# A change to a kernel

A Trainium2 kernel in raw Bass. Each change is traced through the code before it is run; then its result is given, and at the end why.

## The inputs

From the reference program:

~~~python
D_MODEL = 1024
BATCH = 1
SEQ = 512
DEPTH = 2
HEAD_DIM = 64
D_MIX = D_MODEL
N_META = 16
BLOCK = 128
PAD = BLOCK - N_META
ROPE_THETA = 500000.0
ROPE_DIM = HEAD_DIM // 4
NEG = -1e30
DSA_HEADS = 4
IDX_HEADS = 4
IDX_DIM = 64
TOPK_MAX = 256
FOX_HEADS = 4
GLA_HEADS = 4
GLA_DK = 64
GLA_DV = 128
GLA_RANK = 16
GLA_TAU = 16.0
GLA_CHUNK = 64
D_FF = ((8 * D_MODEL + 3 * 256 - 1) // (3 * 256)) * 256
IN_SPLITS = (
    DSA_HEADS * HEAD_DIM, HEAD_DIM, HEAD_DIM,
    IDX_HEADS * IDX_DIM, IDX_HEADS, IDX_DIM,
    FOX_HEADS * HEAD_DIM, FOX_HEADS * HEAD_DIM, FOX_HEADS * HEAD_DIM, FOX_HEADS,
    GLA_HEADS * GLA_DK, GLA_HEADS * GLA_DK, GLA_HEADS * GLA_DV, GLA_HEADS * GLA_DV, GLA_RANK,
)
N_IN = sum(IN_SPLITS)
kernel_name = 'hybrid_dsa_fox_gla_block'
_drawn_inputs = setup_inputs
def setup_inputs(seed: int = 0) -> dict:
    key = jax.random.key(seed)
    ks = jax.random.split(key, 16)
    f32 = jnp.float32
    def normal(k, shape, scale):
        return jax.random.normal(k, shape, f32) * scale
    def gain(k, shape):
        return 1.0 + 0.02 * jax.random.normal(k, shape, f32)
    return {
        'x': normal(ks[0], (BATCH, SEQ, D_MODEL), 1.0),
        'meta_tokens': normal(ks[1], (N_META, D_MODEL), 1.0),
        'attn_norm': gain(ks[2], (DEPTH, D_MODEL)),
        'w_in': normal(ks[3], (DEPTH, D_MODEL, N_IN), D_MODEL ** -0.5),
        'dsa_q_norm': gain(ks[4], (DEPTH, HEAD_DIM)),
        'dsa_k_norm': gain(ks[5], (DEPTH, HEAD_DIM)),
        'fox_q_norm': gain(ks[6], (DEPTH, HEAD_DIM)),
        'fox_k_norm': gain(ks[7], (DEPTH, HEAD_DIM)),
        'fox_f_bias': 2.0 + normal(ks[8], (DEPTH, FOX_HEADS), 0.1),
        'gla_gate_w2': normal(ks[9], (DEPTH, GLA_RANK, GLA_HEADS * GLA_DK), GLA_RANK ** -0.5),
        'gla_gate_b': normal(ks[10], (DEPTH, GLA_HEADS * GLA_DK), 0.1),
        'gla_out_norm': gain(ks[11], (DEPTH, GLA_DV)),
        'w_out': normal(ks[12], (DEPTH, D_MIX, D_MODEL), D_MIX ** -0.5),
        'ffn_norm': gain(ks[13], (DEPTH, D_MODEL)),
        'w_gate_up': normal(ks[14], (DEPTH, D_MODEL, 2 * D_FF), D_MODEL ** -0.5),
        'w_down': normal(ks[15], (DEPTH, D_FF, D_MODEL), D_FF ** -0.5),
    }
def setup_inputs(seed=0):
    import zlib
    import numpy as np
    out = dict(_drawn_inputs(seed))
    spreads = {}
    factors = {'dsa_q_norm': 8.0,
     'dsa_k_norm': 8.0,
     'fox_q_norm': 8.0,
     'fox_k_norm': 8.0,
     'gla_out_norm': 4.125}
    for name, (base, spread) in spreads.items():
        noise = np.random.default_rng([zlib.crc32(name.encode()), seed]).standard_normal(out[name].shape)
        drawn = base * np.exp(spread * noise) if base else spread * noise
        out[name] = jnp.asarray(drawn.astype(out[name].dtype))
    for name, factor in factors.items():
        out[name] = (out[name] * factor).astype(out[name].dtype)
    return out
~~~

## The kernel

This version passes the check below. Parts that the changes do not touch are left out, as marked.

~~~python
from contextlib import ExitStack
import numpy as np
import concourse.bass as bass
from concourse import mybir
F32 = mybir.dt.float32
F32R = mybir.dt.float32r
BF16 = mybir.dt.bfloat16
I32 = mybir.dt.int32
ALU = mybir.AluOpType
ACT = mybir.ActivationFunctionType
AX = mybir.AxisListType
DEPTH, D, SEQ, META = 2, 1024, 512, 16
NB = 5
BLK = -(-(META + SEQ) // NB)
N = -(-NB * BLK // 4) * 4
HALF = N // 2
NT = META + SEQ
CUT = NT // 2
QB = 128
NQ = 1 + SEQ // QB
KT = D // 128
# ... lines 22 to 28 left out
DKIK, IQ, SMALL, DQ, FQ, FK, FV, GQ, GK, GV, GG = 0, 1, 3, 4, 6, 8, 10, 12, 14, 16, 20
N_PROJ, N_OUT, N_GU, N_DN = 24, KT, 2, 3 * KT
UNITS = N_PROJ + N_OUT + N_GU + N_DN
# ... lines 32 to 44 left out
ACC_FFN = 2 + N_OUT + 1
EARLY_HID = 7
ROW_DV, ROW_LR, ROW_FF, ROW_IW = 0, 64, 96, 100
P_ATT, P_FFN, P_DQ, P_DK, P_FQ, P_FK, P_GO, P_GB, P_FB, P_W2 = 0, 8, 16, 17, 18, 19, 20, 21, 23, 24
P_NEXT = P_W2 + 256
N_PAR = P_NEXT + KT
C_ID, C_ONE, C_BLK, C_ROT, C_COS, C_SIN = 0, 128, 256, 384, 512, 512 + N
# ... lines 52 to 61 left out
PLACES = (IQ, IQ + 1, SMALL, FV, GV, GV + 1, GV + 2, GV + 3, DQ, DQ + 1, FQ, FQ + 1, GG, GG + 1, GG + 2, GG + 3,
# ... lines 63 to 70 left out
    return slice(0, QB if i else META)
PE, ACTE, DVEE, POOLE, DMAE = "PE", "ACT", "DVE", "POOL", "DMA"
ENGINES = (PE, ACTE, DVEE, POOLE, DMAE)
PIECES = 3
QUERY_UNITS = (DQ, DQ + 1, IQ, IQ + 1, FQ, FQ + 1, GQ, GQ + 1, GG, GG + 1, GG + 2, GG + 3)
def proj_halves(l):
# ... lines 77 to 82 stand in the diff
    return slice(hf * CUT, (hf + 1) * CUT)
ATTENDED = [[(g, i) for g, i in ATTEND_ORDER if i or l < DEPTH - 1] for l in range(DEPTH)]
HEADS = [[(g, i, h) for g, i in ATTENDED[l] for h in range(4)] for l in range(DEPTH)]
TURNED = [[(g, i, h) for g, i, h in HEADS[l] if i] for l in range(DEPTH)]
NORM_ORDER = [DKIK, DQ, DQ + 1, FQ, FQ + 1, FK, FK + 1] + [GV + h for h in range(4)]
SPLIT_SQUARES = (FQ, FQ + 1, FK, FK + 1, GV, GV + 1, GV + 2, GV + 3)
ROPED = ((DKIK, IQ, IQ + 1), (DQ, DQ + 1))
# ... lines 90 to 95 stand in the diff
MASKS = 12
CLEARED = {"clear_fox": 5, "clear_even": 8, "clear_gla_even": 9, "clear_gla_odd": 10}
def square_step(k):
    return ("square_parts" if k in SPLIT_SQUARES else "square", k)
def chains_of_steps(l):
    choose = []
# ... lines 102 to 104 left out
    return {
        "proj": [("proj", k, hf, p) for k, hf in proj_halves(l) for p in range(PIECES)],
        "prenorm": [("prenorm", 0)],
        "square": [square_step(k) for k in NORM_ORDER],
# ... lines 109 to 116 left out
        "turn_tile": [("turn_tile", k) for k in (SMALL, FV, FV + 1, GV, GV + 1, GV + 2, GV + 3)],
# ... lines 118 to 139 left out
PROJ_AT = [{s: n for n, s in enumerate(proj_halves(l))} for l in range(DEPTH)]
AUX_KINDS = ("prenorm", "norm", "rope", "turn_tile", "gate", "index", "logits", "turn", "meta_turn", "turn_k", "gla_att", "gla_out",
             "gla_kv", "back")
WIDE_KINDS = ("prenorm", "norm", "rope", "turn_tile", "gate", "turn_k", "gla_att", "gla_out")
# ... lines 144 to 146 left out
class Places:
    def __init__(self):
        self.last, self.begun = {}, [0] * RING
    def take(self, job, at):
        width = width_of(job)
        before = {}
        for b in range(at, at + width):
            if b in self.last:
                first, n = self.last[b]
                before[first] = max(n, before.get(first, 0))
        self.begun[at] += 1
        for b in range(at, at + width):
# ... lines 159 to 171 stand in the diff
     DMAE: "AEEAEAGAAEAEAGAAAAAAAAAAAAAAAAA"},
    {PE: "AAAAAABAAADAAAAAAAAAFLAAAAADAAMMAMADAMMAMAFMMAAADMMAAAAADAAAAADAAAAAAXXXAAAYYXAAMMaAMADMAAAAALLAAAXA"
        "PAAPAAAAZYZYXXAZYXAAAaAAAAAZYXbALAZYXZAAYXZYXZbYXAAMAaARRALMAPPALAAAAAALASTSARATRASTSdRATZYXTZYXZAYX"
        "ZYbXdADadZZAYYXADXZYZbXAYXZYXaZYXZDZYAYXdbXZYXZaZYYdXZbXYdZXYaZXYZXZYXYbDZYZYZaZdbfdffff",
     ACTE: "BACADAALPACIIHIDHMMAMCIDAMCMMAMMDMMCIIAJDCIIOADCJAXXXYYJXMaMMADMJALLAPXAPPYYXYXXAaAYPLYXYXYYKXXMaXAL"
          "MPPALALTUTATeTYUXYTAXYCYeXXDeaCYYUDYXXAYXCaYYXXDXYYUXYXaeYYeXXYeXAaXYYXCVXYYXDYVYVaVee",
     DVEE: "AAADAAAFPAIIHIADMHMMIADMNMAMFMMANDAIINANDNAIINAODAXXXNANXMMMMANNNNDANNNNNANNNANXNANNANNXXPXAPAPAPcXA"
# ... lines 179 to 189 left out
ON = {
    "prenorm": (PE, ACTE), "square": (ACTE,), "square_parts": (ACTE, POOLE), "norm": (PE, ACTE, DVEE),
    "gather": (DMAE,), "rope": (PE, DVEE), "spread": (DMAE,), "split_k": (ACTE, DVEE),
# ... lines 193 to 205 left out
    _, k, hf, p = step
# ... lines 207 to 229 left out
PARTS = [(slice(0, CUT), slice(CUT, NT))] * (DEPTH - 1) + [(slice(META, META + SEQ),)]
TOKEN_HALVES = [(slice(0, CUT), slice(CUT, NT))] * (DEPTH - 1) + [(slice(META, META + SEQ // 2), slice(META + SEQ // 2, META + SEQ))]
HALF_WIDTH = [CUT] * (DEPTH - 1) + [SEQ // 2]
class LayerSems:
    def __init__(self, sem, l):
# ... lines 235 to 279 left out
        self.acc_free = sem(f"acc_free_of{l}")
# ... lines 281 to 308 left out
def hybrid_block(nc, hT, weights, groups, params, consts, out):
    with ExitStack() as ctx:
        def sb(name, shape, dt=F32, scope=ctx):
            return scope.enter_context(nc.sbuf_tensor(name, shape, dt))
        def sem(name):
            return ctx.enter_context(nc.semaphore(name))
# ... lines 315 to 322 left out
        raw = sb("raw", [128, 2, KT, 128])
        whi = sb("whi", [128, 2, KT, 128], F32R)
        wlo = sb("wlo", [128, 2, KT, 128], F32R)
# ... lines 326 to 333 left out
        with ExitStack() as rounded_ones:
            sb("before_ones", [128, C_ONE], F32, rounded_ones)
            ones_r = sb("ones_r", [128, C_ROT - C_ONE], F32R, rounded_ones)
        cst = sb("cst", [128, N_CST])
        par_all = sb("par_all", [128, DEPTH, N_PAR])
# ... lines 339 to 342 left out
        sqb = sb("sqb", [128, 2, N])
        with ExitStack() as split_sums:
            sum_parts = sb("sum_parts", [128, 2, N], F32R, split_sums)
        rnb = sb("rnb", [128, 2, N])
        rstd = sb("rstd", [128, NT])
# ... lines 348 to 385 left out
        with ExitStack() as ffn:
# ... lines 387 to 389 left out
            with ExitStack() as form_sums:
                sb("before_forms", [128, 4, BLOCK], F32, form_sums)
                odd_x = sb("odd_x", [128, NT], F32, form_sums)
            with ExitStack() as form_sums:
                sb("before_sums", [128, 4, BLOCK], F32, form_sums)
                sb("beside_odd_x", [128, NT], F32, form_sums)
                form_sum = sb("form_sum", [128, 4, CUT], F32, form_sums)
            with ExitStack() as odd_groups:
# ... lines 398 to 403 left out
                s0 = sb("s0", [128, CUT], F32, odd_groups)
            hhi = sb("hhi", [128, MF, NT], F32R, ffn)
            fhi = sb("fhi", [128, PAIRS, 4, CUT], F32R, ffn)
            flo = sb("flo", [128, PAIRS, 4, CUT], F32R, ffn)
        ps = ctx.enter_context(nc.psum_tensor("ps", [128, 8 * 512], F32))
        gain_loaded = sem("gain_loaded")
        par_rest = sem("par_rest")
# ... lines 411 to 418 stand in the diff
        half_done = sem("half_done")
        xhi_ready = sem("xhi_ready")
        ones_rounded = sem("ones_rounded")
        x_ready = sem("x_ready")
        h_done = sem("h_done")
        stored = sem("stored")
        layer = [LayerSems(sem, l) for l in range(DEPTH)]
# ... lines 426 to 428 left out
        def bank(b, n, rows=slice(0, 128)):
            return ps[rows, b * 512:b * 512 + n]
# ... lines 431 to 436 left out
        def wide(l, b):
            return two_banks(b, CUT) if len(PARTS[l]) == 2 else bank(b, SEQ)
# ... lines 439 to 457 left out
        def place(k):
            return PLACES.index(k)
        def pair(k):
            return slice(place(k), place(k) + 2)
        def gla_q(hd):
            return place((GQ if hd % 2 else FK) + hd // 2)
        def split_q(n):
# ... lines 465 to 470 stand in the diff
            if n % 2:
                return raw4[:, 0], hi_a, sums_a, sums_lo_a, lo_raw_a
            return raw4[:, 1], hi_b, sums_b, sums_lo_b, lo_raw_b
        def group_banks(n):
            v = 4 * (n % 2)
# ... lines 476 to 481 left out
        def _(sp):
            def load_unit(n, b):
                sp.wait_ge(split_done, n + 1)
                sp.dma_start(raw[:, b].rearrange("p k n -> p (k n)"), weights[n]).then_inc(raw_loaded[b], 16)
            def load_h(k):
                sp.dma_start(h[:, k], hT[k * 128:(k + 1) * 128, :]).then_inc(h_loaded[k], 16)
            load_h(0)
            load_unit(0, 0)
            sp.dma_start(cst[:, 0:C_BLK], consts[:, 0:C_BLK]).then_inc(ones_loaded, 16)
# ... lines 491 to 494 left out
            sp.dma_start(par_all[:, 0, P_FFN:], params[0, :, P_FFN:]).then_inc(par_rest, 16)
            for l in range(1, DEPTH):
                sp.dma_start(par_all[:, l], params[l]).then_inc(par_rest, 16)
            for b in range(2):
                load_unit(2 + b, b)
            for l in range(DEPTH):
                ev, g0 = layer[l], l * GROUPS_7
                def proj(k, hf, p):
# ... lines 503 to 525 left out
                def load_group(n):
                    if n == 1:
                        sp.wait_ge(ev.acc_free, 2 + 1)
# ... lines 529 to 547 left out
            for k in range(KT):
                sp.wait_ge(layer[-1].acc_free, ACC_FFN + k + 1)
# ... lines 550 to 553 left out
            sp.wait_ge(layer[-1].acc_free, ACC_FFN + KT + 1)
# ... lines 555 to 557 left out
        def _(pool):
            pool.sem_inc(split_done, 2)
            def split_unit(n, b):
                pool.wait_ge(hi_done, n + 1)
                nc.gpsimd.tensor_tensor(wlo[:, b], raw[:, b], whi[:, b].bitcast(F32),
                                        ALU.subtract).then_inc(split_done, 1)
            for l in range(DEPTH):
                ev, g0 = layer[l], l * GROUPS_7
                split, zeroed = [2 + l * UNITS], [0]
                def proj(k, hf, p):
# ... lines 568 to 576 left out
                def masks():
                    if l:
                        pool.wait_ge(half_done, 4 + 2 * l * UNITS)
                    pool.wait_ge(cst_loaded, 16)
                    pool.wait_ge(split_done, 2 + split[0])
                    nc.gpsimd.memset(lr_parts[:].bitcast(F32), 0.0).then_inc(ev.masks_ready, 1)
                    nc.gpsimd.memset(causal16[:, 0:NT - QB], 0.0).then_inc(ev.masks_ready, 1)
                    pool.wait_ge(ev.masks_ready, 2)
                    nc.gpsimd.tensor_copy(causal16[:, NT - QB:], cols(C_CAU, QB)).then_inc(ev.masks_ready, 1)
# ... lines 586 to 599 left out
                def clear_fox():
                    pool.wait_ge(split_done, 2 + split[0])
# ... lines 602 to 606 left out
                def spread_sums():
                    pool.wait_ge(split_done, 2 + split[0])
# ... lines 609 to 614 left out
                def clear_even():
                    pool.wait_ge(split_done, 2 + split[0])
# ... lines 617 to 620 left out
                def clear_gla_even():
                    pool.wait_ge(split_done, 2 + split[0])
                    pool.wait_ge(ev.parted, 6)
                    cleared(nc.gpsimd.memset(feat[64:128, pair(FK)], 0.0))
                def clear_gla_odd():
                    pool.wait_ge(split_done, 2 + split[0])
                    pool.wait_ge(ev.even_q_ready, 1)
                    cleared(nc.gpsimd.memset(feat[0:64, pair(GQ)], 0.0))
                def square(k):
                    pool.wait_ge(ev.sq_whole, SPLIT_SQUARES.index(k) + 1)
                    pool.wait_ge(ev.sq_ready, SQUARES[k] + 1)
# ... lines 632 to 640 stand in the diff
                    split_unit(l * UNITS + n, n % 2)
        @block.tensor
        def _(pe):
            pe.sem_inc(half_done, 4)
            for l in range(DEPTH):
                ev, par, g0 = layer[l], par_all[:, l], l * GROUPS_7
                ident, ones = cols(C_ID, 128), cols(C_ONE, 128)
                def job_begin(job):
                    p, _, before = AUX[l][job]
                    for q, n in before:
                        pe.wait_ge(ev.job_taken[q], n)
                    return 4 + p, ev.job_done[p]
# ... lines 653 to 655 left out
                def high_pass(n, b, bank_no, cut, x, ks, first=False):
                    for k in ks:
                        for t in range(2):
                            nc.tensor.matmul(bank(bank_no, cut.stop - cut.start), whi[:, b, k % KT], x(k)[t][:, cut],
                                             start=(first and k == ks[0] and t == 0), stop=False)
                def low_pass(n, b, bank_no, cut, x, ks, last=False):
                    for k in ks:
                        ins = nc.tensor.matmul(bank(bank_no, cut.stop - cut.start), wlo[:, b, k % KT], x(k)[0][:, cut],
                                               start=False, stop=(last and k == ks[-1]))
                    return ins
                def unit_part(b, n, bank_no, hf, parts, x, order=range(KT), first=True, last=True, waits={}):
                    if hf == 0:
                        pe.wait_ge(hi_done, l * UNITS + (n + 1))
                    for k in order:
                        for w in waits.get(k, ()):
                            pe.wait_ge(*w)
                        high_pass(n, b, bank_no, parts[hf], x, (k,), first and k == order[0])
                    if hf == 0:
                        pe.wait_ge(split_done, l * UNITS + (n + 3))
                    low_pass(n, b, bank_no, parts[hf], x, order, last).then_inc(half_done, 2 // len(parts))
                def x_tiles(k):
# ... lines 677 to 679 left out
                def prenorm(which):
                    b0, done = job_begin(("prenorm", which))
                    if which == 0:
                        pe.wait_ge(h_done, l * KT + KT)
                    else:
                        pe.wait_ge(ev.sum_split, 1)
                        for hf, cut in enumerate(PARTS[l]):
                            for part in range(2):
                                ins = nc.tensor.matmul(bank(b0 + hf, cut.stop - cut.start), ones_r[:, 0:128],
                                                       sum_parts[:, part, cut], start=(part == 0), stop=(part == 1))
                        ins.then_inc(done, 1)
                        return
                    for hf, cut in enumerate(PARTS[0]):
                        ins = nc.tensor.matmul(bank(b0 + hf, cut.stop - cut.start), ones_r[:, 0:128].bitcast(F32), rnb[:, 0, cut],
# ... lines 694 to 734 stand in the diff
                        if q >= 3:
                            k3, hf3 = proj_halves(l)[q - 3]
# ... lines 737 to 744 stand in the diff
                    if begins:
                        pe.wait_ge(split_done, l * UNITS + (k + 3))
                    for n in range(KT):
                        ins = nc.tensor.matmul(o, wlo[:, k % 2, n], xhi[:, n, cut], start=False, stop=(n == KT - 1))
                    ins.then_inc(half_done, 2 if proj_first(l, k) else 1)
                def norm(k):
                    b0, done = job_begin(("norm", k))
                    pe.wait_ge(ones_rounded, 1)
                    at = C_BLK - C_ONE if k < GV else 0
# ... lines 754 to 757 left out
                    for hf in range(2):
                        half = slice(hf * HALF, (hf + 1) * HALF)
                        if k in SPLIT_SQUARES:
                            for part in range(2):
                                ins = nc.tensor.matmul(bank(b0 + hf, HALF), ones_r[:, at:at + 128], sq_parts[:, part, half],
                                                       start=(part == 0), stop=(part == 1))
                        else:
                            ins = nc.tensor.matmul(bank(b0 + hf, HALF), ones_r[:, at:at + 128].bitcast(F32),
                                                   sqb[:, SQUARES[k] % 2, half], start=True, stop=True)
                    ins.then_inc(done, 1)
                def rope(n):
                    b0, done = job_begin(("rope", n))
# ... lines 770 to 774 left out
                    ins.then_inc(done, 1)
                def turn_tile(k):
                    b0, done = job_begin(("turn_tile", k))
# ... lines 778 to 785 left out
                    ins.then_inc(done, 1)
                def turn_k(t):
                    b0, done = job_begin(("turn_k", t))
                    pe.wait_ge(ev.decayed, 2)
                    turn_blocks(feat[:, place(GK + t), :], b0, done)
                def turn_blocks(src, b0, done):
# ... lines 792 to 794 left out
                    ins.then_inc(done, 1)
                def gate(t):
                    b0, done = job_begin(("gate", t))
# ... lines 798 to 802 left out
                    ins.then_inc(done, 1)
# ... lines 804 to 811 left out
                def index(i, hd):
                    b0, done = job_begin(("index", i, hd))
# ... lines 814 to 816 left out
                    split_products(slice(0, QB), keys_at(b0, n), n, split_q(hd)[:, tokens_of(i)], 1).then_inc(done, 1)
                def logits(g, i, hd):
                    b0, done = job_begin(("logits", g, i, hd))
                    n = keys_to(i)
                    at = keys_at(b0, n)
                    if g == 0:
                        pe.wait_ge(ev.key_split, 4)
                        pe.wait_ge(ev.query_split, 4 + hd + 1)
                        split_products(rows_of(i), at, n, split_q(4 + hd)[:, tokens_of(i)], 0).then_inc(done, 1)
# ... lines 826 to 833 left out
                    ins.then_inc(done, 1)
                def turn(g, i, hd):
                    b0, done = job_begin(("turn", g, i, hd))
# ... lines 837 to 841 left out
                    ins.then_inc(done, 1)
# ... lines 843 to 857 left out
                def meta_turn(g, i):
                    b0, done = job_begin(("meta_turn", g, i))
                    pe.wait_ge(ev.probs_ready, LOGITS[l][(g, i, 3)] + 1)
                    rows = rows_of(i).stop
                    nc.tensor.transpose(bank(b0, rows), p_meta[0:rows, GROUPS[l][(g, i)] % 2].rearrange("p h c -> p (h c)"),
                                        cols(C_ID, rows, slice(0, rows))).then_inc(done, 1)
# ... lines 864 to 869 left out
                def back(g, i):
                    b0, done = job_begin(("back", g, i))
# ... lines 872 to 876 left out
                    ins.then_inc(done, 1)
# ... lines 878 to 880 left out
                def gla_att(c):
                    b0, done = job_begin(("gla_att", c))
# ... lines 883 to 889 left out
                    ins.then_inc(done, 1)
                def gla_out(c):
                    b0, done = job_begin(("gla_out", c))
                    wait_taken(("gla_att", c))
                    if c == 0:
                        for t in range(4):
                            wait_taken(("turn_tile", GV + t))
# ... lines 897 to 905 left out
                    ins.then_inc(done, 1)
                def gla_kv(c):
                    b0, done = job_begin(("gla_kv", c))
                    if c == 0:
                        for t in range(2):
                            wait_taken(("turn_k", t))
                        for t in range(4):
                            wait_taken(("turn_tile", GV + t))
# ... lines 914 to 917 left out
                    ins.then_inc(done, 1)
# ... lines 919 to 921 left out
                def out(part):
                    if part < 2:
# ... lines 924 to 926 left out
                        pe.wait_ge(hi_done, l * UNITS + (U_OUT + part + 1))
                        pe.wait_ge(split_done, l * UNITS + (U_OUT + part + 3))
# ... lines 929 to 944 left out
                    for n in range(2):
                        for hf in range(len(parts)):
                            ks = mixer_tiles[1] if (n, hf) in early else range(KT)
                            high_pass(n, n, 2 * n + hf, parts[hf], mix_tiles, ks, (n, hf) not in early)
                            low_pass(n, n, 2 * n + hf, parts[hf], mix_tiles, ks, True).then_inc(half_done, 2 // len(parts))
# ... lines 950 to 957 left out
                with pe.Fori(1, N_OUT // 2) as j:
                    for b in range(2):
                        pe.wait_ge(ev.acc_free, j * 2 + (b + 1))
                        for hf in range(len(parts)):
                            unit_part(b, j * 2 + (U_OUT + b), 2 * b + hf, hf, parts, mix_tiles)
                for ks in (range(KT - 1), (KT - 1,)):
                    for n in range(2):
                        pe.wait_ge(ev.acc_free, N_OUT + n + 1)
                        pe.wait_ge(hi_done, l * UNITS + (U_GU + n + 1))
                        for hf in range(len(parts)):
                            for k in ks:
                                pe.wait_ge(x_ready, l * (2 * KT) + (KT + k + 1))
                                high_pass(n, n, 2 * n + hf, parts[hf], x_tiles, (k,), k == 0)
                for n in range(2):
                    pe.wait_ge(split_done, l * UNITS + (U_GU + n + 3))
                    for hf in range(len(parts)):
                        low_pass(n, n, 2 * n + hf, parts[hf], x_tiles, range(KT), True).then_inc(half_done, 2 // len(parts))
# ... lines 975 to 1011 left out
                for n in range(1, GROUPS_7 + 1):
                    _, hi, _, sums_lo, lo_raw = group_slot(n)
                    at, seen = group_banks(n), 3 * (g0 + n - 1)
                    if n == 2:
                        pe.wait_ge(ev.acc_free, ACC_FFN)
# ... lines 1017 to 1047 left out
                with pe.Fori(1, KT // 2) as j:
                    for b in range(2):
                        pe.wait_ge(ev.acc_free, j * 2 + (ACC_FFN + b - 1))
                        for s, kts in enumerate(DN_PARTS):
# ... lines 1052 to 1056 left out
        def _(act):
            act.dma_start(par_all[:, 0, P_ATT:P_ATT + KT], params[0, :, P_ATT:P_ATT + KT]).then_inc(gain_loaded, 16)
            for k in (1, 3, 5, 7):
                act.dma_start(h[:, k], hT[k * 128:(k + 1) * 128, :]).then_inc(h_loaded[k], 16)
            nc.scalar.preload_act_table_set("natural_log_exp_and_others")
            eps, eps64 = cols(C_EPS, 1), cols(C_EPS64, 1)
            def x_high(k, gain, of=slice(0, NT)):
                nc.scalar.activation(xhi[:, k, of], h[:, k, of], ACT.Copy, scale=gain).then_inc(xhi_ready, 1)
            def square_of(k, slot, of=slice(0, NT)):
                return nc.scalar.activation(sqb[:, slot, of], h[:, k, of], ACT.Square)
# ... lines 1067 to 1082 stand in the diff
                half0 = l * (2 * UNITS) + 4
                raw0 = l * (8 * UNITS)
                own = [0]
                def round_unit(n, slot):
                    act.wait_ge(half_done, n * 2 + (half0 - 2))
                    act.wait_ge(raw_loaded[slot], (n - slot) * 8 + (raw0 + 16))
                    round_slot(slot)
# ... lines 1090 to 1102 left out
                def prenorm(which):
                    act.wait_ge(cst_loaded, 16)
                    m = l if which else 0
                    rsqrt_mean(("prenorm", which), D, rstd[:], m)
                    nc.scalar.activation(rstd[:, TOKENS[m]], rstd[:, TOKENS[m]], ACT.Exp, scale=-0.5).then_inc(ev.rstd_ready, 1)
                def proj(k, hf, p):
                    round_unit(k + 2, k % 2)
                def square(k):
# ... lines 1111 to 1120 left out
                    elif n == 0 and l == 0:
                        act.wait_ge(cst_loaded, 16)
                        act.wait_ge(ones_loaded, 16)
                        nc.scalar.activation(ones_r[:], cst[:, C_ONE:C_ROT], ACT.Copy).then_inc(ones_rounded, 1)
                    if k in SPLIT_SQUARES:
                        nc.scalar.activation(sqb[:, 0], feat[:, place(k)], ACT.Square).then_inc(ev.sq_whole, 1)
                        nc.scalar.activation(sq_parts[:, 1], feat[:, place(k)], ACT.Square).then_inc(ev.sq_ready, 1)
                    else:
                        nc.scalar.activation(sqb[:, n % 2], feat[:, place(k)], ACT.Square).then_inc(ev.sq_ready, 1)
# ... lines 1130 to 1141 left out
                def split_q_hi(n):
# ... lines 1143 to 1149 left out
                    nc.scalar.activation(split_q(n)[r], feat[r, place(k), 0:NT], ACT.Copy).then_inc(ev.query_hi, 1)
# ... lines 1151 to 1243 left out
                def turn(g, i, hd):
# ... lines 1245 to 1248 left out
                    nc.scalar.activation(probs_t[:, t % 2, 0:i].rearrange("p j q -> p (j q)"), bank(b0, i * QB), ACT.Copy).then_inc(taken, 1)
                def meta_turn(g, i):
# ... lines 1251 to 1254 left out
                    nc.scalar.activation(p_meta_t[:, n % 2, rows], bank(b0, rows.stop), ACT.Copy).then_inc(taken, 1)
# ... lines 1256 to 1261 left out
                def silu(hd):
                    act.wait_ge(ev.feat_ready, 2 * (GG + hd) + 2)
# ... lines 1264 to 1272 left out
                def mixed(g, i):
# ... lines 1274 to 1278 left out
                    nc.scalar.activation(mix_hi[:, 2 * g:2 * g + 2, tokens_of(i)],
                                         bank(b0, 2 * QB).rearrange("p (t q) -> p t q", t=2)[:, :, rows_of(i)], ACT.Copy).then_inc(ev.mixed_hi, 1)
                def gla_mix(hd):
                    act.wait_ge(ev.gla_mixed, hd + 1)
                    nc.scalar.activation(mix_hi[:, 4 + hd], feat[:, place(GG + hd)], ACT.Copy).then_inc(ev.gla_hi, 1)
# ... lines 1284 to 1295 left out
                def raw_high(n):
                    raw_blocks, hi, _, _, _ = group_slot(n)
                    act.wait_ge(sv.group_loaded[n % 2], 16 * loads_before(l, n))
                    if n == 2:
                        act.wait_ge(half_done, half0 + 2 * (U_GU + 2))
# ... lines 1301 to 1311 left out
                for m in range(KT):
                    if m < KT - 1:
                        round_unit(U_OUT + m + 2, m % 2)
                    act.wait_ge(ev.acc_free, 2 + m + 1)
# ... lines 1316 to 1320 left out
                    else:
                        wait_done(("norm", GV + 3))
                    square_of(m, m % 2, of).then_inc(ev.sq_ready, 1)
# ... lines 1324 to 1333 left out
                nc.scalar.activation(sum_parts[:, 0, of], rstd[:, of], ACT.Copy).then_inc(ev.sum_hi, 1)
# ... lines 1335 to 1337 left out
                def snapshot(n, product, bank_name, to):
                    act.wait_ge(sv.product_done, done_at(l, n, product))
                    nc.scalar.activation(to, bank(group_banks(n)[bank_name], width), ACT.Copy).then_inc(sv.snapped, 1)
# ... lines 1341 to 1387 left out
                for m in range(KT):
                    for v in ahead.get(m, (3 * m + 2, 3 * m + 3, 3 * m + 4)):
                        if l < DEPTH - 1 or U_DN + v < UNITS:
                            round_unit(U_DN + v, v % 2)
                    act.wait_ge(ev.acc_free, ACC_FFN + m + 1)
                    if l < DEPTH - 1:
                        x_high(m, par[:, P_NEXT + m:P_NEXT + m + 1])
                        act.wait_ge(h_done, l * KT + (KT + m - 1))
                        square_of(m, m % 2).then_inc(ev.sq_ready, 1)
                    if m == 1:
                        round_unit(U_DN + 7, 1)
        @block.vector
        def _(dve):
            def x_low(k, gain, n, of=slice(0, NT)):
                dve.wait_ge(xhi_ready, n + 1)
# ... lines 1403 to 1415 stand in the diff
                half0 = l * (2 * UNITS) + 4
                own = [0]
                def chain(ins):
                    own[0] += 1
                    ins.then_inc(ev.dve_step, 1)
                    dve.wait_ge(ev.dve_step, own[0])
                dve.sem_inc(ev.acc_free, 2)
                chain(nc.vector.memset(feat[:, :, NT:N], 0.0))
# ... lines 1424 to 1428 left out
                    return 4 + p, ev.job_taken[p], n
                def proj(k, hf, p):
                    if (k, hf) == proj_halves(l)[0]:
                        dve.wait_ge(ev.rstd_ready, 1)
                    if k == GG and hf == proj_first(l, k):
# ... lines 1434 to 1440 stand in the diff
                    dve.wait_ge(ev.rn_ready, n + 1)
                    dve.wait_ge(ev.feat_ready, 2 * k + 2)
                    if k < GV:
                        rows = slice(0, 64) if k == DKIK else slice(0, 128)
                        g = NORMED[k]
                        nc.vector.scalar_tensor_tensor(feat[rows, place(k)], feat[rows, place(k)], par[rows, g:g + 1], rnb[rows, n % 2],
                                                       ALU.mult, ALU.mult).then_inc(ev.normed, 1)
                    else:
                        nc.vector.scalar_tensor_tensor(feat[:, place(k)], feat[:, place(k)], par[:, P_GO:P_GO + 1], rnb[:, n % 2],
                                                       ALU.mult, ALU.mult).then_inc(ev.normed, 1)
                    dve.wait_ge(ev.normed, n + 1)
                def rope(n):
# ... lines 1453 to 1456 left out
                    nc.vector.tensor_tensor(halves(other), two_banks(b0)[rows], halves(cols(C_SIN, N, rows)), ALU.mult).then_inc(taken, 1)
                    chain(nc.vector.tensor_tensor(x, x, cols(C_COS, N, rows), ALU.mult))
                    dve.wait_ge(taken, m)
                    nc.vector.tensor_tensor(x, x, other, ALU.add).then_inc(ev.roped, 1)
                def split_k(m):
                    dve.wait_ge(ev.key_hi, 4 - 2 * m)
                    r = head_rows(m)
                    for hh in (m, 1 - m):
                        nc.vector.tensor_tensor(kk[head_rows(hh), 2 * m + 1, 0:NT], feat[r, place(DKIK), 0:NT],
                                                kk[r, 2 * m, 0:NT].bitcast(F32), ALU.subtract).then_inc(ev.key_split, 1)
                def split_q_lo(n):
# ... lines 1468 to 1470 left out
                    nc.vector.tensor_tensor(split_q(n)[head_rows(1 - hh)], feat[r, place(k), 0:NT], split_q(n)[r].bitcast(F32),
                                            ALU.subtract).then_inc(ev.query_split, 1)
# ... lines 1473 to 1476 left out
                def gate_sum(t):
                    for c in range(NB):
                        of = feat[:, place(GG + 2 + t), block_of(c)]
                        own[0] += 1
                        nc.vector.tensor_tensor_scan(feat[:, place(GG + t), block_of(c)], of, of, 0.0, ALU.add, ALU.min).then_inc(ev.dve_step, 1)
                    dve.wait_ge(ev.dve_step, own[0])
                def gate_arg():
# ... lines 1484 to 1486 left out
                    nc.vector.tensor_tensor(coef[:, :, 0:NB - 1], coef[:, :, 0:NB - 1], mid[:, :, 1:NB], ALU.add).then_inc(ev.decay_arg, 1)
# ... lines 1488 to 1495 left out
                def gate_split():
                    low = slice(ROW_LR, ROW_LR + RANK)
                    dve.wait_ge(ev.gate_hi, 1)
                    nc.vector.tensor_tensor(w2_parts[low], par[low, P_W2:P_W2 + 256], w2_parts[low].bitcast(F32),
                                            ALU.subtract).then_inc(ev.gate_parts, 1)
                    dve.wait_ge(ev.gate_hi, 2)
                    nc.vector.tensor_tensor(lr_parts[32:32 + RANK], feat[low, place(SMALL)], lr_parts[low].bitcast(F32),
                                            ALU.subtract).then_inc(ev.gate_parts, 1)
                def fox_log():
# ... lines 1505 to 1507 left out
                    nc.vector.tensor_tensor_scan(fox_gate(), xnb[fox_rows, 1], xnb[fox_rows, 1], 0.0, ALU.add, ALU.min).then_inc(ev.fox_ready, 1)
                def decays():
                    dve.wait_ge(ev.decay_exp, 2)
                    dve.wait_ge(ev.feat_ready, 2 * (GK + 1) + 2)
                    nc.vector.scalar_tensor_tensor(feat[:, pair(GQ)], feat[:, pair(GQ)], 0.125, feat[:, pair(GG)],
                                                   ALU.mult, ALU.mult).then_inc(ev.decayed, 1)
                    nc.vector.tensor_tensor(feat[:, pair(GK)], feat[:, pair(GK)], feat[:, pair(GG + 2)],
                                            ALU.mult).then_inc(ev.decayed, 1)
# ... lines 1516 to 1553 left out
                def select(i):
                    nk = keys_to(i)
                    sc = score[:, i % 2, 0:nk]
                    if nk - TOPK <= 16:
# ... lines 1558 to 1567 left out
                        nc.vector.scalar_tensor_tensor(sc, sc, NEG, causal_to(nk), ALU.mult, ALU.add).then_inc(ev.selected, 1)
                    else:
                        chain(nc.vector.tensor_scalar(score[:, i % 2, 0:nk], score[:, i % 2, 0:nk], TAKEN / 2, NEG, ALU.is_gt, ALU.mult))
                        nc.vector.tensor_tensor(score[:, i % 2, tokens_of(i)], score[:, i % 2, tokens_of(i)],
                                                causal16[:, NT - QB:], ALU.add).then_inc(ev.selected, 1)
                    dve.wait_ge(ev.selected, i)
                def logits(g, i, hd):
# ... lines 1575 to 1589 left out
                    nc.vector.tensor_tensor_reduce(probs[rows, u % 3, 0:nk], ps[rows, at:at + nk], hide, -1.0, -TAKEN,
                                                   ALU.add, ALU.min, stat[rows, 0, w:w + 1]).then_inc(taken, 1)
                def scale(g, i):
# ... lines 1593 to 1599 left out
                    nc.vector.tensor_tensor(o_tok[rows].rearrange("p (h d) -> p h d", h=4), o[:, :, 0:64],
                                            stat[rows, 1, w:w + 4].rearrange("p (h a) -> p h a", a=1)
                                            .broadcast_to([rows.stop, 4, 64]), ALU.mult).then_inc(ev.heads_ready, 1)
                def mixed(g, i):
# ... lines 1604 to 1606 left out
                    nc.vector.tensor_tensor(mix_lo[:, tiles, tokens_of(i)],
                                            bank(b0, 2 * QB).rearrange("p (t q) -> p t q", t=2)[:, :, rows_of(i)],
                                            mix_hi[:, tiles, tokens_of(i)].bitcast(F32), ALU.subtract).then_inc(taken, 1)
# ... lines 1610 to 1618 left out
                def gla_kv(c):
# ... lines 1620 to 1635 left out
                    nc.vector.tensor_tensor(new, new, coef[:, :, c:c + 1].broadcast_to([128, 2, 128]),
                                            ALU.mult).then_inc(ev.state_ready, 1)
                    dve.wait_ge(ev.state_ready, c + 1)
                def silu(hd):
                    dve.wait_ge(ev.sigmoid_ready, hd + 1)
                    dve.wait_ge(ev.feat_ready, 2 * (GG + hd) + 2)
                    nc.vector.tensor_tensor(feat[:, place(GG + hd)], feat[:, place(GG + hd)], xnb[:, hd % 2], ALU.mult).then_inc(ev.silu_done, 1)
                def gla_mix(hd):
                    dve.wait_ge(ev.silu_done, 4)
                    nc.vector.tensor_tensor(feat[:, place(GG + hd)], feat[:, place(GV + hd)], feat[:, place(GG + hd)], ALU.mult).then_inc(ev.gla_mixed, 1)
# ... lines 1646 to 1678 left out
                def split_unit(n, b):
                    dve.wait_ge(hi_done, l * UNITS + n + 1)
                    nc.vector.tensor_tensor(wlo[:, b], raw[:, b], whi[:, b].bitcast(F32), ALU.subtract).then_inc(split_done, 1)
# ... lines 1682 to 1922 left out
~~~

## The check

Each version is built for the chip and then run in the instruction-level simulator with its race detector on. The run must end, and the outputs must be finite and agree with the reference within bounds. A version can fail by a data race, a semaphore race, a deadlock, NaN or inf, wrong values, a read of memory that it has not written, or a refusal by the build. The simulator fills memory that was never written with NaN and refuses most reads of bytes that still belong to an earlier tile.

## Change 1, to the kernel above

~~~diff
--- before.py
+++ after.py
@@ -77,6 +77,9 @@
     return [(k, hf) for k in range(N_PROJ) for hf in range(2) if hf or l < DEPTH - 1 or k not in QUERY_UNITS]
 def proj_first(l, k):
     return 1 if l == DEPTH - 1 and k in QUERY_UNITS else 0
+def proj_bank(l, k, hf):
+    q = PROJ_AT[l][(k, hf)]
+    return q if l == 0 and q < 4 else q % 3
 def proj_cut(l, k, hf):
     if proj_first(l, k):
         return slice(META, META + SEQ)
@@ -90,6 +93,8 @@
 ROPE_ORDER = ROPED[0] + ROPED[1]
 ROPE_ROWS = (slice(48, 64), slice(112, 128))
 SPLIT_Q = [(IQ, 0), (IQ, 1), (IQ + 1, 0), (IQ + 1, 1), (DQ, 0), (DQ, 1), (DQ + 1, 0), (DQ + 1, 1)]
+START = (0, 1, 3, 2, 5, 4, 7, 6)
+START_UNITS = 2
 SPLIT_AFTER = {2: 2, 4: 4, 6: 6}
 PARTED = (FQ, FQ + 1, FK, FK + 1)
 CLEARS = ("masks", "clear_fox", "spread_sums", "clear_even", "clear_gla_even", "clear_gla_odd")
@@ -159,13 +164,13 @@
             self.last[b] = (at, self.begun[at])
         return at, self.begun[at], sorted(before.items())
 STEPS_OF = (
-    {PE: "AAABAAAAAADAAAAAAAAAAAAAFAAAAAALAAAAAAAAADAMAMAADAMAMAMMAAMMFMMADAAAAAAAAADAAAAPPAAXXAAXAADAAXALAAaA"
+    {PE: "AAABAAAAAAAAAAAADAAAAAAAFAAAAAALAAAAAAAAADAMAMAADAMAMAMMAAMMFMMADAAAAAAAAADAAAAPPAAXXAAXAADAAXALAAaA"
         "ALbAAdAADAAAAAXXXAXXAXAaXAYXAYAbMXAMaAdAMAAAMZYZAXYXZAYXZYXbAAdAAAAZYXZAZAYXALPZAAARRAAPLAYXAYXMAaMa"
         "bAAAdLZZYAXYXZZbYXYAdZYAZZXXYXAAYLXATSARSAaAATRATRASSATTaZbYXAdZDZYXYXAADZYXZbYAdADZAYaAAZDYZAAXXZXb"
         "AYdXAYXAAaAZYXZYXZYXZbYadZYZYZfZbfdfff",
      ACTE: "BACDAAAPLAHHICIDAMMCIIDMAMCMMMMMMDJACOADIICJPPIIAPXXDAXXLJaALCeDAJXXXXXXAXaYYXMMaeXAMMYYXYXYePAYXXKY"
           "AXXLPAPLYXYMaXaMALeYYXXYXeYYYXXXLAXTYaTAUTTTCYaXeDCXYXYDCAYXeDCYYUDYaAXXXeYUXXYaAYUXYXVYXYVVVYeYae",
-     DVEE: "AAADAAAAFAAPAAHHIIADAMMIIADMMAMMMMFNDANANANOADIIANIIAXXXANNXNADNNANNcNANNNADNNANXXXPXXXAXePXMMcMMXAA"
+     DVEE: "AAAADAAAFAAPAAHHIIADAMMIIADMMAMMMMFNDANANANOADIIANIIAXXXANNXNADNNANNcNANNNADNNANXXXPXXXAXePXMMcMMXAA"
           "NNANNXXPcPXXAAeePAXXANNNANRRNNAXMMXMNMcANNeAXNXcXNeNNXXXANXNNSSARNANRNNRSSANUNcXNeNXDXNANDcXNeNDANNU"
           "DAXXXcXeAXUAXUXVVXWcVVWWWece",
      POOLE: "AAQAQAAAACACAQQCAAACAQAAAQAAAAACCCACAA",
@@ -411,8 +416,7 @@
         ones_loaded = sem("ones_loaded")
         cst_loaded = sem("cst_loaded")
         h_loaded = [sem(f"h_loaded{k}") for k in range(KT)]
-        sq_even = sem("sq_even")
-        sq_odd = sem("sq_odd")
+        squared = sem("squared")
         raw_loaded = [sem("raw_loaded0"), sem("raw_loaded1")]
         hi_done = sem("hi_done")
         split_done = sem("split_done")
@@ -465,6 +469,8 @@
             tile = (q_split[:, 0], q_split[:, 1], mix_hi[:, place(IQ)], q_keys, mix_hi[:, place(IQ + 1)], q_tables[:, 0],
                     mix_lo[:, place(DQ) - KT], q_tables[:, 1])[n]
             return tile[:, 0:NT]
+        def start_square(n):
+            return feat[:, place((GV, GG)[n // 4] + n % 4), 0:NT]
         def fox_q(hd):
             return q_odd[:, hd // 2] if hd % 2 else feat[:, place(FQ + hd // 2)]
         def group_slot(n):
@@ -632,9 +638,8 @@
                     nc.gpsimd.tensor_tensor(sq_parts[:, 0], sqb[:, 0], sq_parts[:, 1].bitcast(F32), ALU.subtract).then_inc(ev.sq_split, 1)
                 do = dict(proj=proj, square_parts=square, masks=masks, clear_fox=clear_fox, spread_sums=spread_sums, clear_even=clear_even,
                           clear_gla_even=clear_gla_even, clear_gla_odd=clear_gla_odd)
-                for b in range(2):
-                    if l == 0:
-                        split_unit(b, b)
+                if l == 0:
+                    pool.wait_ge(split_done, 2 + START_UNITS)
                 for step in ORDER[l][POOLE]:
                     do[step[0]](*step[1:])
                 for n in range(U_DN, UNITS + (2 if l < DEPTH - 1 else 0)):
@@ -694,41 +699,41 @@
                                                start=True, stop=True)
                     ins.then_inc(done, 1)
                 def first_halves():
-                    halves_now = proj_halves(l)[:3 if l else 2]
+                    if l == 0:
+                        halves_now = proj_halves(l)[:2 * START_UNITS]
+                        for b in range(START_UNITS):
+                            pe.wait_ge(hi_done, b + 1)
+                            for i, k in enumerate(START):
+                                pe.wait_ge(x_ready, i + 1)
+                                for hf in range(2):
+                                    high_pass(b, b, proj_bank(l, b, hf), proj_cut(l, b, hf), x_tiles, (k,), i == 0)
+                        for b in range(START_UNITS):
+                            pe.wait_ge(split_done, b + 3)
+                            for hf in range(2):
+                                low_pass(b, b, proj_bank(l, b, hf), proj_cut(l, b, hf), x_tiles, range(KT), True).then_inc(half_done, 1)
+                            if b == 0:
+                                pe.wait_ge(ones_loaded, 16)
+                                prenorm(0)
+                        return [("proj", n, hf, p) for n, hf in halves_now for p in range(PIECES)] + [("prenorm", 0)]
+                    halves_now = proj_halves(l)[:3]
                     x_first = l * (2 * KT)
                     pe.wait_ge(hi_done, l * UNITS + 1)
-                    if l == 0:
-                        b0, done = job_begin(("prenorm", 0))
-                        for k in range(KT):
-                            pe.wait_ge(x_ready, x_first + k + 1)
-                            for n, hf in halves_now:
-                                high_pass(n, n, PROJ_AT[l][(n, hf)], proj_cut(l, n, hf), x_tiles, (k,), k == 0)
-                            if k == 0:
-                                pe.wait_ge(ones_loaded, 16)
-                            pe.wait_ge(sq_odd if k % 2 else sq_even, k // 2 + 1)
-                            square = (rnb if k % 2 else sqb)[:, k // 2 % 2]
-                            for hf, cut in enumerate(PARTS[0]):
-                                ins = nc.tensor.matmul(bank(b0 + hf, CUT), ones, square[:, cut], start=(k == 0), stop=(k == KT - 1))
-                            ins.then_inc(h_done, 1)
-                        pe.wait_ge(h_done, KT)
-                        pe.sem_inc(done, 1)
-                    else:
-                        for ks in (range(KT - 1), (KT - 1,)):
-                            for n, hf in halves_now:
-                                pe.wait_ge(layer[l - 1].acc_free, ACC_FFN + KT - 1 + PROJ_AT[l][(n, hf)] // 2)
-                                pe.wait_ge(hi_done, l * UNITS + n + 1)
-                                for k in ks:
-                                    pe.wait_ge(x_ready, x_first + k + 1)
-                                    high_pass(n, n, PROJ_AT[l][(n, hf)], proj_cut(l, n, hf), x_tiles, (k,), k == 0)
-                        prenorm(0)
+                    for ks in (range(KT - 1), (KT - 1,)):
+                        for n, hf in halves_now:
+                            pe.wait_ge(layer[l - 1].acc_free, ACC_FFN + KT - 1 + PROJ_AT[l][(n, hf)] // 2)
+                            pe.wait_ge(hi_done, l * UNITS + n + 1)
+                            for k in ks:
+                                pe.wait_ge(x_ready, x_first + k + 1)
+                                high_pass(n, n, proj_bank(l, n, hf), proj_cut(l, n, hf), x_tiles, (k,), k == 0)
+                    prenorm(0)
                     for n, hf in halves_now:
                         pe.wait_ge(split_done, l * UNITS + (n + 3))
-                        low_pass(n, n, PROJ_AT[l][(n, hf)], proj_cut(l, n, hf), x_tiles, range(KT), True).then_inc(half_done, 2 if proj_first(l, n) else 1)
+                        low_pass(n, n, proj_bank(l, n, hf), proj_cut(l, n, hf), x_tiles, range(KT), True).then_inc(half_done, 2 if proj_first(l, n) else 1)
                     return [("proj", n, hf, p) for n, hf in halves_now for p in range(PIECES)] + [("prenorm", 0)]
                 def proj(k, hf, p):
                     q, cut = PROJ_AT[l][(k, hf)], proj_cut(l, k, hf)
                     begins = hf == proj_first(l, k)
-                    o = bank(q % 3, cut.stop - cut.start)
+                    o = bank(proj_bank(l, k, hf), cut.stop - cut.start)
                     if p == 0:
                         if begins:
                             pe.wait_ge(hi_done, l * UNITS + (k + 1))
@@ -737,8 +742,6 @@
                             pe.wait_ge(ev.feat_ready, 2 * k3 + hf3 + 1)
                     if p < 2:
                         for n in range(p * KT // 2, (p + 1) * KT // 2):
-                            if q == 0:
-                                pe.wait_ge(x_ready, l * (2 * KT) + (n + 1))
                             nc.tensor.matmul(o, whi[:, k % 2, n], xhi[:, n, cut], start=(n == 0), stop=False)
                             nc.tensor.matmul(o, whi[:, k % 2, n], xlo[:, n, cut], start=False, stop=False)
                         return
@@ -1067,16 +1070,16 @@
             def round_slot(b):
                 return nc.scalar.activation(whi[:, b], raw[:, b], ACT.Copy).then_inc(hi_done, 1)
             act.wait_ge(gain_loaded, 16)
-            for k in range(KT):
+            for k in START:
                 act.wait_ge(h_loaded[k], 16)
                 x_high(k, par_all[:, 0, P_ATT + k:P_ATT + k + 1])
-                if k in (0, 5):
-                    act.wait_ge(raw_loaded[k // 5], 16)
-                    round_slot(k // 5)
-                if k % 2 == 0:
-                    if k >= 4:
-                        act.wait_ge(h_done, k - 3)
-                    square_of(k, k // 2 % 2).then_inc(sq_even, 1)
+                if k == 0:
+                    act.wait_ge(raw_loaded[0], 16)
+                    round_slot(0)
+            act.wait_ge(raw_loaded[1], 16)
+            round_slot(1)
+            for n, k in enumerate(START):
+                nc.scalar.activation(start_square(n), h[:, k], ACT.Square).then_inc(squared, 1)
             act.wait_ge(par_rest, 16 * DEPTH)
             for l in range(DEPTH):
                 ev, par, g0 = layer[l], par_all[:, l], l * GROUPS_7
@@ -1403,13 +1406,19 @@
                 nc.vector.scalar_tensor_tensor(xlo[:, k, of], h[:, k, of], gain, xhi[:, k, of].bitcast(F32), ALU.mult,
                                                ALU.subtract).then_inc(x_ready, 1)
             dve.wait_ge(gain_loaded, 16)
-            for k in range(KT):
-                if k % 2:
-                    dve.wait_ge(h_loaded[k], 16)
-                    if k >= 4:
-                        dve.wait_ge(h_done, k - 3)
-                    nc.vector.tensor_tensor(rnb[:, k // 2 % 2, 0:NT], h[:, k], h[:, k], ALU.mult).then_inc(sq_odd, 1)
-                x_low(k, par_all[:, 0, P_ATT + k:P_ATT + k + 1], k)
+            def split_first(b):
+                dve.wait_ge(hi_done, b + 1)
+                nc.vector.tensor_tensor(wlo[:, b], raw[:, b], whi[:, b].bitcast(F32), ALU.subtract).then_inc(split_done, 1)
+            for n, k in enumerate(START):
+                x_low(k, par_all[:, 0, P_ATT + k:P_ATT + k + 1], n)
+            split_first(0)
+            dve.wait_ge(squared, 2)
+            nc.vector.tensor_tensor(rnb[:, 0, 0:NT], start_square(0), start_square(1), ALU.add).then_inc(h_done, 2)
+            for n in range(2, KT):
+                dve.wait_ge(squared, n + 1)
+                dve.wait_ge(h_done, n)
+                nc.vector.tensor_tensor(rnb[:, 0, 0:NT], rnb[:, 0, 0:NT], start_square(n), ALU.add).then_inc(h_done, 1)
+            split_first(1)
             dve.wait_ge(par_rest, 16 * DEPTH)
             for l in range(DEPTH):
                 ev, par, g0 = layer[l], par_all[:, l], l * GROUPS_7
@@ -1434,7 +1443,7 @@
                         dve.wait_ge(ev.decayed, 2)
                     dve.wait_ge(half_done, half0 + (2 * k + hf + 1))
                     cut = proj_cut(l, k, hf)
-                    nc.vector.tensor_tensor(feat[:, place(k), cut], bank(PROJ_AT[l][(k, hf)] % 3, cut.stop - cut.start), rstd[:, cut],
+                    nc.vector.tensor_tensor(feat[:, place(k), cut], bank(proj_bank(l, k, hf), cut.stop - cut.start), rstd[:, cut],
                                             ALU.mult).then_inc(ev.feat_ready, 2 if proj_first(l, k) else 1)
                 def norm(k):
                     n = NORMS[k]
~~~

### Trace

1. Hunks in diff order.
- `proj_bank` added: PSUM bank of a projection half; bank 3 becomes possible at l=0.
- `START`, `START_UNITS` added: k order 0,1,3,2,5,4,7,6; two units.
- `STEPS_OF[0]`: on PE the first D (norm) moves later; on DVE it moves by one A.
- Semaphores `sq_even`, `sq_odd` go; `squared` comes.
- `start_square(n)`: columns 0:NT of the GV and GG slots of `feat`.
- Pool: its two first splits become a wait for `split_done` 4.
- PE `first_halves`: at l=0 four halves, and the prenorm through `prenorm(0)`. `proj` uses `proj_bank` and loses its `x_ready` wait.
- ACT prologue: START order, rounding of slot 1 after the x tiles, eight squares into `feat`.
- DVE prologue: x_low in START order, split of unit 0, sum into `rnb[:, 0]`, split of unit 1. The DVE `proj` reads `proj_bank`.

2. Banks. NT=528, CUT=264. At l=0 `proj_halves` has 48 entries, so q=0..3 are (0,0),(0,1),(1,0),(1,1) in banks 0,1,2,3; each output is 264 fp32, within a bank.
- Does the wait on q-3 still protect a reused bank? q=4 goes to bank 1, waits for q=1, its last user. q=5 goes to bank 2, waits for q=2.
- q=6 goes to bank 0, whose last user is q=0, yet the wait names q=3: `feat_ready` 2*1+1+1 = 4. DVE increments that count in unit order, so 4 includes q=0. q=7 (bank 1) waits for q=4; from there the stride of three holds.
- Aux jobs start at `4 + p`. Among the other users of bank 3, attention work needs features evicted by DVE after its q=3 read.

3. Accumulation flags. `high_pass(..., (k,), i == 0)` gives start only at k=0, t=0, one per bank, and each bank holds one group. The PSUM page of the Trainium skill says a start clears the whole bank's bits in the written quadrants, so four open groups in four banks do not disturb each other. The prenorm's banks are separate too.

4. x order. ACT increments `xhi_ready` in START order. DVE calls `x_low(k, ..., n)`, which waits for n+1 with n the position: tile 3 is n=2 and waits for 3, the third x_high, which is tile 3. PE waits `x_ready, i + 1`, the same position. Last: k=6, i=7, wait 8. `h[:, k]` is loaded before x_high through `h_loaded[k]`. Low passes follow all eight waits, so their `range(KT)` order is harmless. The removed `if q == 0` wait was for a half that `first_halves` now covers on both layers.

5. Weights and `split_done`. Two engines increment it: Pool by 2 at the start, DVE by 1 twice. Could DVE's increment satisfy a wait meant for Pool's? `split_first(0)` waits `hi_done` 1, which follows `raw_loaded[0]`, which follows SP's `wait_ge(split_done, 1)` in `load_unit(0, 0)`: Pool's 2 is in before. DVE takes it to 3 and 4; Pool goes on only at `2 + START_UNITS` = 4, so its next increment is ordered.
- SP's `load_unit(2, 0)` waits for 3, after unit 0's split has read `raw[:, 0]`; `load_unit(3, 1)` waits for 4.
- PE's low passes wait for 3 and 4.
- ACT overwrites `whi[:, 0]` for unit 2 at `half_done` 2*2+8-4-2 = 6; PE starts at 4 and unit 0's halves bring 5 and 6. The TensorE page states that matmuls complete in program order, so the high passes are over as well.

6. Prenorm operand. `prenorm(0)` at l=0 now multiplies `ones_r[:, 0:128].bitcast(F32)`, but the write to `ones_r` stands in ACT's `square`, which comes after B in "BACD". Is this a read of unwritten memory? `ones_r` is allocated in a closed scope behind `before_ones` of C_ONE columns, and `cst` is allocated next at the same start. So `ones_r` column 0 is `cst` column C_ONE=128, filled by `cst[:, 0:C_BLK]`, columns 0 to 256. PE waits `ones_loaded` 16 directly before. These are the bytes the former `ones` named. The later in-place rounding follows ACT's prenorm, which waits for the PE job, so there is no race either.

7. The sum. ACT fills slots n=0..7 and increments `squared`. DVE waits 2, writes `rnb[:, 0, 0:NT]`, `h_done` += 2. For n=2 it waits `squared` 3 and `h_done` 2, then 3; n=7 waits 8 and 7, then 8. Each in-place add waits for the former one's completion, which the VectorE page requires since program order alone does not make a read-after-write safe. PE waits `l * KT + KT` = 8: met exactly. Later `h_done` bases remain multiples of KT, as the eight former PE increments gave. All square operands are fp32, SBUF, full partitions, so legal.

8. `feat` as scratch. Who else touches GV and GG slots early? DVE's `memset(feat[:, :, NT:N], 0.0)` uses other columns. The first eviction waits `rstd_ready`, which follows the PE prenorm, which follows `h_done` 8; GV and GG come much later still. The printed Pool clears of `feat` (FK, GQ) need `parted` or `even_q_ready`. `rnb[:, 0]` is next rewritten for a norm whose PE job comes after the prenorm's reads. `sqb` is not used at the start any more, so no old reader is lost. Any alias of `feat` is not printed.

9. Cycles. PE stops between the two low passes for `h_done` 8. DVE's adds need ACT's squares, which come after `raw_loaded[1]` and `round_slot(1)`; neither needs PE. `split_first(1)` follows the adds, also free of PE. SP's wait for 3 sits after the first parameter loads; where unit 1 is loaded is left out (lines 491 to 494), but the earlier prologue needed it without any split too.
- ACT then runs B, A (round unit 2: `half_done` 6, raw after split 3), C (DKIK square), D.
- PE's norm is now after q=4: q=4 needs `hi_done` 3, given by the A before C, and `split_done` 5 from Pool, which waits only for 4 and that rounding. Its bank needs DVE's q=1.
- DVE does four evictions, then the norm; q=3 needs `half_done` 8, produced in `first_halves`. No cycle.

10. Step lists. `first_halves` returns 4*3+1 = 13 steps at l=0. The new PE string begins AAAB and then at least nine A, so those 13 are a prefix; had D kept its place after six, it would have lain inside. At l=1 ten steps are returned as before. How the list is consumed is left out; both a prefix and a membership test agree with it. Moving a letter changes no letter count.

11. Removed pieces. The printed waits on `sq_even` and `sq_odd` go with their increments. `pe.sem_inc(done, 1)` is replaced by `ins.then_inc(done, 1)` in `prenorm`, still one increment, now on the last matmul itself. `job_begin` is still called once.

12. Weighing. No fault was met. The riskiest new access is PE's read of `ones_r` before its rounding, closed by the shared address with `cst` and `pe.wait_ge(ones_loaded, 16)`; next is bank 3, closed by `feat_ready` 4 at q=6. What remains is other users of bank 3 and aliases of `feat`. The forecast is a pass.

Verdict before the run: it passes the check (chance of passing: 86 in 100).

### Result

The version read memory that it had not written, or went out of bounds.

~~~text
RuntimeError: Attempt to read data for sbuf tensor ones_r (id: 22) accessed memory that's potentially conflicting with
  - cst (line 317, 
~~~

## Trying a fix

The message, cut after `cst (line 317, `, says that a read through `ones_r` touches bytes that conflict with `cst`. `ones_r` starts behind `before_ones`, C_ONE = 128 columns wide, and `cst` reuses that space, so `ones_r[:, 0:128]` covers `cst[:, 128:256]`. At l=0 the only earlier write is the DMA into `cst[:, 0:C_BLK]`; ACT writes `ones_r` in the first `square`, and that step follows its prenorm, which waits for this product. Change 1's call `prenorm(0)` at l=0 therefore reads under a name that does not yet own the bytes; the old loop used `ones`. The repair must read through `cst` at l=0 and keep `ones_r` at l=1. Rounding earlier would need a new order on ACT. The printed `norm` waits for `ones_rounded`.

~~~diff
--- before.py
+++ after.py
@@ -696,5 +696,5 @@
                         return
                     for hf, cut in enumerate(PARTS[0]):
-                        ins = nc.tensor.matmul(bank(b0 + hf, cut.stop - cut.start), ones_r[:, 0:128].bitcast(F32), rnb[:, 0, cut],
+                        ins = nc.tensor.matmul(bank(b0 + hf, cut.stop - cut.start), ones_r[:, 0:128].bitcast(F32) if l else ones, rnb[:, 0, cut],
                                                start=True, stop=True)
                     ins.then_inc(done, 1)
~~~

At l=0 the product reads `ones`, written by the DMA that `pe.wait_ge(ones_loaded, 16)` covers, and the rounding into `ones_r` still follows that job through ACT's prenorm. At l=1 the rounded owner is read as before. No count, space or order changes. The run stopped early, so a later fault may have been hidden: the squares in the GV and GG slots of `feat`, bank 3, or the moved steps. These look ordered in the printed lines, which favours a pass. Chance of passing: 84 in 100.

The patched version passed the check.

The pass confirms that the operand's name at layer 0 was what the check refused. It does not test a chip, on which the patched version was not run. The patch only quiets the check: the matmul reads the same bytes after the same wait, so it gives up neither overlap nor any part of the change. ACT could instead round `ones_r` before its prenorm, with PE waiting for `ones_rounded`.

## Why change 1 failed

The deciding rule is the check's: most reads, this matmul's among them, are refused while their bytes still belong to another tensor. Before the change, layer 0 read `ones`, and only later layers called `prenorm(0)`, after the rounding had written `ones_r`. By the code's addresses a chip would have read the right ones: only the checker objects (not run on a chip). The definition of `cols`, through which `ones` is taken to name columns of `cst`, is in left-out lines.

The trace in hindsight. Step 6 went wrong. It asked the right question, "Is this a read of unwritten memory?", and then closed on equal addresses: "These are the bytes the former `ones` named." That settles the values on a chip, not whether the check lets one tensor's name read what was written under another.

The check's text already said that the simulator refuses most reads of bytes belonging to an earlier tile. The printed code showed that `ones_r` and `cst` are separate `sb(...)` tensors, and that the old layer-0 branch kept `prenorm(0)` to its `else`. Step 12 named this as the riskiest access and closed it in the same way, with the shared address and `ones_loaded`.

To carry over. When a change adds a read, or moves one to another point, and its operand is one of two tensors laid over the same bytes, check that those bytes were last written under the name being read; equal addresses and a wait on the load do not satisfy this checker.
